# A change to a kernel

A Trainium2 kernel in Tile. Each change is traced through the code before it is run; then its result is given, and at the end why.

## The inputs

From the reference program:

~~~python
D_MODEL = 1024
BATCH = 1
SEQ = 256
DEPTH = 2
GRID_W = 64
CTX_LEN = 256
HEAD_DIM = 128
FNET_GROUPS = 4
FNET_GROUP_DIM = 64
FNET_WIDTH = FNET_GROUPS * FNET_GROUP_DIM
GQA_Q_HEADS = 6
GQA_KV_HEADS = 2
GQA_GROUP = GQA_Q_HEADS // GQA_KV_HEADS
AB_IN_WIDTH = FNET_WIDTH + (GQA_Q_HEADS + 2 * GQA_KV_HEADS) * HEAD_DIM
AB_OUT_WIDTH = FNET_WIDTH + GQA_Q_HEADS * HEAD_DIM
ROPE_THETA = 10000.0
Q_BLOCK = 128
NA_HEADS = 8
NA_WIDTH = NA_HEADS * HEAD_DIM
NA_KH = 8
NA_KW = 16
NA_ROWS_PER_BLOCK = Q_BLOCK // GRID_W
NEG_INF = -1e30
N_EXPERTS = 64
TOP_K = 8
EXPERT_DIM = 256
SHARED_DIM = 256
ROUTE_SCALE = 2.5
MOE_BLOCK = 128
DN_ALPHA = (2 * DEPTH) ** 0.25
DN_BETA = (8 * DEPTH) ** -0.25
N_EVEN = (DEPTH + 1) // 2
N_ODD = DEPTH // 2
LN_EPS = 1e-6
RMS_EPS = 1e-6
kernel_name = "hybrid_fourier_gqa_natten_moe_deepnorm"
_drawn_inputs = setup_inputs
def setup_inputs(seed: int = 0) -> dict:
    key = jax.random.key(seed)
    ks = iter(jax.random.split(key, 32))
    D = D_MODEL
    def nrm(shape, scale):
        return jax.random.normal(next(ks), shape, jnp.float32) * scale
    return {
        "x": nrm((BATCH, SEQ, D), 1.0),
        "c": nrm((BATCH, D), 1.0),
        "ctx": nrm((BATCH, CTX_LEN, D), 1.0),
        "c_ctx": nrm((D,), 1.0),
        "w_mod": nrm((DEPTH, D, 6 * D), 0.5 * D ** -0.5),
        "b_mod": nrm((DEPTH, 6 * D), 0.02),
        "ln1_g": 1.0 + nrm((DEPTH, D), 0.05),
        "ln1_b": nrm((DEPTH, D), 0.02),
        "ln2_g": 1.0 + nrm((DEPTH, D), 0.05),
        "ln2_b": nrm((DEPTH, D), 0.02),
        "ab_w_in": nrm((N_EVEN, D, AB_IN_WIDTH), D ** -0.5),
        "ab_w_fnet": nrm((N_EVEN, FNET_GROUPS, FNET_GROUP_DIM, FNET_GROUP_DIM), FNET_GROUP_DIM ** -0.5),
        "ab_q_norm": 1.0 + nrm((N_EVEN, HEAD_DIM), 0.05),
        "ab_k_norm": 1.0 + nrm((N_EVEN, HEAD_DIM), 0.05),
        "ab_w_out": nrm((N_EVEN, AB_OUT_WIDTH, D), AB_OUT_WIDTH ** -0.5 * DN_BETA),
        "na_w_in": nrm((N_ODD, D, 3 * NA_WIDTH), D ** -0.5),
        "na_rpb": nrm((N_ODD, NA_HEADS, 2 * NA_KH - 1, 2 * NA_KW - 1), 0.5),
        "na_w_out": nrm((N_ODD, NA_WIDTH, D), NA_WIDTH ** -0.5 * DN_BETA),
        "moe_w_router": nrm((DEPTH, D, N_EXPERTS), D ** -0.5),
        "moe_bias": nrm((DEPTH, N_EXPERTS), 0.01),
        "moe_w_gate": nrm((DEPTH, N_EXPERTS, D, EXPERT_DIM), D ** -0.5),
        "moe_w_up": nrm((DEPTH, N_EXPERTS, D, EXPERT_DIM), D ** -0.5),
        "moe_w_down": nrm((DEPTH, N_EXPERTS, EXPERT_DIM, D), EXPERT_DIM ** -0.5 * DN_BETA),
        "sh_w_gate": nrm((DEPTH, D, SHARED_DIM), D ** -0.5),
        "sh_w_up": nrm((DEPTH, D, SHARED_DIM), D ** -0.5),
        "sh_w_down": nrm((DEPTH, SHARED_DIM, D), SHARED_DIM ** -0.5 * DN_BETA),
    }
def setup_inputs(seed=0):
    import zlib
    import numpy as np
    out = dict(_drawn_inputs(seed))
    spreads = {}
    factors = {'ctx': 3.64, 'ab_q_norm': 8.0, 'ab_k_norm': 8.0, 'na_rpb': 8.0}
    for name, (base, spread) in spreads.items():
        noise = np.random.default_rng([zlib.crc32(name.encode()), seed]).standard_normal(out[name].shape)
        drawn = base * np.exp(spread * noise) if base else spread * noise
        out[name] = __import__('jax').numpy.asarray(drawn.astype(out[name].dtype))
    for name, factor in factors.items():
        out[name] = (out[name] * factor).astype(out[name].dtype)
    return out
~~~

## The kernel

This version passes the check below. Parts that the changes do not touch are left out, as marked.

~~~python
# ... lines 1 to 5 stand in the diff
from concourse import mybir
from concourse.bass import ds
from concourse._compat import with_exitstack
F32 = mybir.dt.float32
F32R = mybir.dt.float32r
BF = mybir.dt.bfloat16
I32 = mybir.dt.int32
AF = mybir.ActivationFunctionType
OP = mybir.AluOpType
AX = mybir.AxisListType
PSUM = bass.MemoryType.PSUM
DRAM = bass.MemoryType.DRAM
D = 1024
NTOK = 256
HD = 128
NE = 64
NJ = 8
FF = 256
ALPHA = 4.0 ** 0.25
EPS = 1e-6
SCALE = HD ** -0.5
RSCALE = 2.5
FAR = 4096.0
MAXB = 96
NK4 = 13
GRP = 2
SG = 8
class Plan:
    def __init__(self, layer):
        self.rank, self.cap, self.jobs = [], [], []
        if layer == 0:
            self.ahead = 3
            self.tail = 0
            by = {}
            d = self.ahead
            for lanes, n in ((5, 2), (4, 6), (3, 25), (2, 27), (1, 1)):
                by[lanes] = list(range(d, d + n))
# ... lines 43 to 54 stand in the diff
                k = min(range(3), key=lambda i: (done[i] + 0.5) / n[i])
                done[k] += 1
                if k == 0:
                    self.single(self.col(by[4].pop(0), 4))
                elif k == 1:
                    a, b, c = self.col(by[3].pop(0), 3), self.col(by[3].pop(0), 3), self.col(by[2].pop(0), 2)
                    self.jobs.append([(a, 0, 3, 0), (b, 3, 1, 0)])
                    self.jobs.append([(b, 0, 2, 32), (c, 2, 2, 0)])
                else:
                    self.pair(by[2].pop(0), by[2].pop(0))
            a, b = self.col(by[3].pop(0), 3), self.col(by[1].pop(0), 1)
            self.jobs.append([(a, 0, 3, 0), (b, 3, 1, 0)])
        else:
            self.ahead = 4
            self.pair(0, 1)
            self.pair(2, 3)
            big, rest = list(range(4, 9)), list(range(9, 63))
            for k in range(32):
                if k % 6 == 2:
                    self.single(self.col(big.pop(0), 4))
                elif rest:
                    self.pair(rest.pop(0), rest.pop(0))
            while rest:
                self.pair(rest.pop(0), rest.pop(0))
            self.single(self.col(63, 4))
        assert sorted(self.rank) == list(range(NE))
    def col(self, rank, lanes):
        self.rank.append(rank)
        self.cap.append(32 * lanes)
        return len(self.rank) - 1
    def single(self, c):
        self.jobs.append([(c, 0, 4, 0)])
    def pair(self, r0, r1):
        self.jobs.append([(self.col(r0, 2), 0, 2, 0), (self.col(r1, 2), 2, 2, 0)])
PLANS = [Plan(0), Plan(1)]
NJOB = [len(p.jobs) for p in PLANS]
@with_exitstack
def tile_block(ctx: ExitStack, tc: tile.TileContext, I, out):
    nc = tc.nc
    V, A, G, T, S = nc.vector, nc.scalar, nc.gpsimd, nc.tensor, nc.sync
    const = ctx.enter_context(tc.tile_pool(name="const", bufs=1))
    wp = ctx.enter_context(tc.tile_pool(name="wp", bufs=1))
    keep = ctx.enter_context(tc.tile_pool(name="keep", bufs=1))
    pp = ctx.enter_context(tc.tile_pool(name="pp", bufs=8, space=PSUM))
    dp = ctx.enter_context(tc.tile_pool(name="dp", bufs=1, space=DRAM))
    def bank(dt=F32):
        return pp.tile([128, 512], dt, name="bank", tag="bank")
    def w16(shape, name="w16", dt=F32):
        return wp.tile(shape, dt, name=name, tag="w16", bufs=4)
    def w8(shape, name="w8"):
        return wp.tile(shape, F32, name=name, tag="w8", bufs=3)
    def k4(shape, name="k4", dt=F32):
        return keep.tile(shape, dt, name=name, tag="k4", bufs=NK4)
    def k2(shape, name="k2", dt=F32):
        return keep.tile(shape, dt, name=name, tag="k2", bufs=5)
    def t8(shape, name="t8", dt=F32R):
        return keep.tile(shape, dt, name=name, tag="t8", bufs=4)
# ... lines 112 to 119 left out
        T.matmul(p, xh, wh, start=first, stop=False)
        T.matmul(p, xl, wh, start=False, stop=False)
        T.matmul(p, xh, wl, start=False, stop=last)
    class Stream:
        def __init__(self, ahead):
            self.items, self.n_load, self.n_work, self.ahead = [], 0, 0, ahead
        def add(self, load, work):
            self.items.append([load, work, None])
        def tick(self, n=1):
            for _ in range(n):
                if self.n_work == len(self.items):
                    return
                while self.n_load < min(self.n_work + self.ahead, len(self.items)):
                    it_ = self.items[self.n_load]
                    it_[2] = it_[0]()
                    self.n_load += 1
                it_ = self.items[self.n_work]
# ... lines 137 to 139 left out
        def drain(self):
            self.tick(len(self.items))
    ident = const.tile([128, 128], F32, name="ident")
    S.dma_start(ident, I["ident"])
    xt = []
    for t in range(4):
        x = k4([128, D], f"x{t}")
        src = I["x"] if t < 2 else I["ctx"]
        S.dma_start(x, src[0, (t % 2) * 128:(t % 2) * 128 + 128, :])
        xt.append(x)
    acc = {}
    cc = const.tile([16, 128], F32, name="cc")
    S.dma_start(cc[0:8], I["c"].rearrange("o (j p) -> (o j) p", p=128))
    S.dma_start(cc[8:16], I["c_ctx"].rearrange("(j p) -> j p", p=128))
    it = const.tile([128, 512], F32, name="it")
    G.iota(it, pattern=[[1, 512]], base=-int(FAR), channel_multiplier=0, allow_small_or_imprecise_dtypes=True)
    ib = const.tile([128, 160], BF, name="ib")
# ... lines 157 to 159 left out
    pid = const.tile([128, 1], F32, name="pid")
    G.iota(pid, pattern=[[1, 1]], base=0, channel_multiplier=1, allow_small_or_imprecise_dtypes=True)
    dif = k2([128, 128], "dif")
    G.iota(dif, pattern=[[1, 128]], base=0, channel_multiplier=-1, allow_small_or_imprecise_dtypes=True)
    ub = const.tile([128, 128], BF, name="ub")
    V.tensor_scalar(ub, dif, 0.0, None, op0=OP.is_gt)
    uinc = const.tile([64, 64], F32, name="uinc")
    V.tensor_scalar(uinc, dif[:64, :64], 0.0, None, op0=OP.is_ge)
    onesb = const.tile([128, 128], BF, name="onesb")
    V.memset(onesb, 1.0)
# ... lines 170 to 173 left out
    rkc, rko, capr, jmask = [], [], [], []
    for l, pl in enumerate(PLANS):
        r = const.tile([64, 2], F32, name=f"rkc{l}")
        V.tensor_scalar(r[:, 0:1], pid[:64], pl.ahead - 0.5, float(NE), op0=OP.is_gt, op1=OP.mult)
        V.tensor_scalar(r[:, 1:2], pid[:64], pl.ahead - 0.5, 1e6, op0=OP.is_lt, op1=OP.mult)
        V.tensor_sub(r[:, 1:2], r[:, 1:2], pid[:64])
        rkc.append(r)
    sel = const.tile([128, 2], F32, name="sel")
    S.dma_start(sel, I["sel"])
# ... lines 183 to 185 left out
    T.transpose(b0[:, :16], cc, ident[:16, :16])
# ... lines 187 to 190 left out
    def columns(src, name):
        t = const.tile([8, 128], F32, name=name + "r")
        S.dma_start(t, src.rearrange("(j p) -> j p", p=128))
        p = bank()
        T.transpose(p[:, :8], t, ident[:8, :8])
# ... lines 196 to 203 left out
    def mod_columns(l, raw, s, p):
        m = k2([128, 512], "mods")
# ... lines 206 to 210 left out
    def mod_bias(l):
        return columns(I["b_mod"][l, 0:D], f"bsh{l}"), columns(I["b_mod"][l, D:2 * D], f"bsc{l}")
    def mod_affine(l, raw, bsh, bsc):
        a = const.tile([128, NJ, 2], F32, name=f"acol{l}")
        b = const.tile([128, NJ, 2], F32, name=f"bcol{l}")
        V.tensor_add(b, raw[:, 0], bsh[:, :, None].to_broadcast([128, NJ, 2]))
        V.tensor_scalar(bsc, bsc, 1.0, None, op0=OP.add)
        V.tensor_add(a, raw[:, 1], bsc[:, :, None].to_broadcast([128, NJ, 2]))
        if l:
            g = columns(I["ln2_g"][l - 1], f"lg{l}")
            be = columns(I["ln2_b"][l - 1], f"lb{l}")
            tb = const.tile([128, NJ, 2], F32, name=f"tb{l}")
            V.tensor_mul(tb, a, be[:, :, None].to_broadcast([128, NJ, 2]))
            V.tensor_add(b, b, tb)
            V.tensor_mul(a, a, g[:, :, None].to_broadcast([128, NJ, 2]))
        acol[l], bcol[l] = a, b
    MODROW = {"g1": 0, "B2": 1, "A2": 2, "g2": 3, "lg": 4, "lb": 5}
    mwt = I["w_mod"].rearrange("l (j p) n -> l p j n", p=128)
    def mod_stream(st, l, slices, mp, raw=None):
        stt = {}
        def finish():
# ... lines 232 to 235 left out
            for sx in range(2):
                r = slice(8 * sx, 8 * sx + 8)
                G.dma_start(bm[r], I["b_mod"][l, 2 * D:].rearrange("(q j p) -> j q p", q=4, p=128))
                for q, nm in enumerate(("ln1_g", "ln1_b")):
                    G.dma_start(ln[r, q], I[nm][l].rearrange("(j p) -> j p", p=128))
            V.tensor_add(m, m, bm)
            V.tensor_scalar(m[:, 2], m[:, 2], 1.0, None, op0=OP.add)
# ... lines 243 to 245 left out
            V.tensor_scalar(ln, ln, ALPHA, None, op0=OP.mult)
# ... lines 247 to 277 left out
    def modrow(l, nm, s):
        return rows(rowsd[l, MODROW[nm], s], 128)
# ... lines 280 to 300 left out
    def softmax(p, nk, mixp, scale, bias=None):
        ps = k2([128, 512], "ps")
# ... lines 303 to 321 left out
    def project(w, out_mm, tick, n=4):
        ps = [bank() for _ in range(n)]
        for jj in range(0, NJ, 2):
# ... lines 325 to 358 left out
    def mixer_ab(mp, st, raw1):
# ... lines 360 to 378 left out
        for q, nm in enumerate(("ab_q_norm", "ab_k_norm")):
# ... lines 380 to 422 left out
        for n in (2, 1, 0):
            ps = project(ws[n], token_major(h), lambda: (st.tick(2), pend.pop(0)() if pend else None))
            for t in range(4):
# ... lines 426 to 429 left out
                elif n == 2:
                    A.copy(vf[1][:, t], ps[t][:, 256:])
                A.copy(pj[:, :nh * 128], ps[t][:, c0:c0 + nh * 128])
                pend.append(lambda pj=pj, t=t, n=n, nh=nh: heads(pj[:, :nh * 128], t, int(n == 2), (0, 2, 6)[n], nh))
        for f in pend:
            f()
        yh, yl = [[t8([128, 4, 512], "yT") for _ in range(2)] for _ in range(2)]
        dft = k4([128, 2, 512], "dft")
        S.dma_start(dft, I["dft"].rearrange("(t p) n -> p t n", p=128))
        cd = mp.tile([64, 2, 64], F32, name="cd")
        G.dma_start(cd, I["dftc"].rearrange("k a b -> a k b"))
        wf = mp.tile([64, 4, 64], F32, name="wf")
        G.dma_start(wf, I["ab_w_fnet"][0].rearrange("g a b -> a g b"))
# ... lines 443 to 474 left out
        def attend(h, s, t, ps):
# ... lines 476 to 479 left out
            transpose_P(ps, n * 128, PT, t * 128)
# ... lines 481 to 486 left out
            j, sl = 2 + h, slice(s * 256, s * 256 + 256)
            split(yh[j // 4][:, j % 4, sl], yl[j // 4][:, j % 4, sl], p[:, :256])
        units = [(h, s, t) for h in (2, 3, 4, 5, 0, 1) for s in range(2) for t in range(2)]
        extra = {2: lambda: fourier_a(0), 5: lambda: fourier_b(0), 8: lambda: fourier_a(1), 11: lambda: fourier_b(1)}
        sms = {}
        for i in range(len(units) + 2):
            if i < len(units):
                sms[i] = score(*units[i])
# ... lines 495 to 497 left out
            if i >= 2:
                attend(*units[i - 2], sms.pop(i - 2))
        return (lambda q, j, sl: (yh, yl)[q][j // 4][:, j % 4, sl]), wo
    def mixer_na(mp):
        W = I["na_w_in"][0].rearrange("(j p) n -> p j n", p=128)
        def load(c):
            w = w16([128, NJ, 512])
            S.dma_start(w, W[:, :, c * 512:c * 512 + 512])
# ... lines 506 to 508 left out
        for t in range(2):
            b = w8([128, 8, 256], name="bias")
            S.dma_start(b, I["na_bias"][t])
            bt.append(b)
        h = make_hT(1)
        yT = [k4([128, 4, 256], "yT") for _ in range(2)]
        kv, qT = {}, {}
        def fill(n, tick):
            kv[n] = w16([128, 8, 512], "kv")
            qT[n] = k4([128, 4, 256], "qT")
            wk, wq, wv = ws.pop(n)
            ps = project(wk, channel_major(h, 512), tick)
            for i in range(4):
                A.copy(kv[n][:, i], ps[i])
            if n == 0:
                ws[1] = [load(3)]
            ps = project(wq, channel_major(h, 256), tick)
            for i in range(4):
                A.activation(qT[n][:, i], ps[i][:, :256], AF.Copy, scale=SCALE)
            if n == 0:
                ws[1].append(load(1))
            ps = project(wv, token_major(h), tick)
            for i in range(4):
                A.copy(kv[n][:, 4 + i], ps[i])
            if n == 0:
                ws[1].append(load(5))
# ... lines 535 to 539 left out
        def attend(n, hh, t, ps):
# ... lines 541 to 543 left out
            transpose_P(ps, 512, PT, t * 128)
# ... lines 545 to 550 left out
        def attention(n):
            units = [(n, hh, t) for hh in range(4) for t in range(2)]
            sms = {}
            for i in range(len(units) + 2):
                if i < len(units):
                    sms[i] = score(*units[i])
                if i >= 2:
                    attend(*units[i - 2], sms.pop(i - 2))
                yield
        fill(0, lambda: None)
        g = attention(0)
        fill(1, lambda: next(g, None))
        for _ in g:
            pass
        wo = []
        for n in range(2):
            w = w16([128, NJ, 512])
            S.dma_start(w, I["na_w_out"][0].rearrange("(j p) n -> p j n", p=128)[:, :, n * 512:n * 512 + 512])
            wo.append(w)
# ... lines 570 to 573 left out
        pos_ = [[bank(), bank()] for _ in range(2)]
        todo = [(t, n, j) for t in range(2) for n in range(2) for j in range(4)]
        for _ in attention(1):
            for _ in range(2):
                if todo:
                    part(*todo.pop(0))
        for a_ in todo:
            part(*a_)
        def out_of(t):
            for n in range(2):
                for j in range(4, 8):
                    part(t, n, j)
            return pos_[t]
        return out_of
    def norm_h2(l, t, ps, rw_, mp):
        g1, A2, B2, lg, lb = rw_
        x = xt[t]
        for n in range(2):
            sl = slice(n * 512, n * 512 + 512)
            tmp = k2([128, 512], "tmp")
            V.tensor_mul(tmp, ps[n], g1[:, sl])
            V.scalar_tensor_tensor(x[:, sl], x[:, sl], ALPHA, tmp, op0=OP.mult, op1=OP.add)
        normalize(x, mp)
        h2 = k4([128, D], "h2")
        V.tensor_mul(h2, x, A2)
        hp = k4([128, NJ, 128], "hp")
        V.tensor_add(hp.rearrange("t j p -> t p j"), h2.rearrange("t (p j) -> t p j", j=NJ),
                     B2.rearrange("t (p j) -> t p j", j=NJ))
        G.tensor_mul(x, x, lg)
        G.tensor_add(x, x, lb)
        S.dma_start(h2d[t * 128:t * 128 + 128, :], hp.rearrange("t j p -> t (j p)"))
        if l == 0:
            S.dma_start(xd[t * 128:t * 128 + 128, :], x)
        return hp
    def transpose_h2(hp):
        hT = k4([128, NJ, 128], "h2T")
        for q in range(2):
            p = bank()
            for j in range(4):
                T.transpose(p[:, j * 128:j * 128 + 128], hp[:, q * 4 + j], ident)
            A.copy(hT[:, q * 4:q * 4 + 4], p.rearrange("p (j q) -> p j q", j=4))
        return hT
    h2d = dp.tile([512, D], F32, name="h2d")
    xd = dp.tile([512, D], F32, name="xd")
    def moe(l, out_of, nt, mp):
        n2 = nt * 128
        pl = PLANS[l]
        NS = pl.ahead
        def load_gu(g_ap, u_ap):
            w = w16([128, 2, NJ, FF])
            S.dma_start(w[:, 0], g_ap.rearrange("o (p j) n -> p (o j) n", j=NJ))
            S.dma_start(w[:, 1], u_ap.rearrange("o (p j) n -> p (o j) n", j=NJ))
            return w
        def load_dn(d_ap):
# ... lines 628 to 637 stand in the diff
        S.dma_start(cst, I[f"cols{l}"])
        jm = mp.tile([128, NJOB[l], 3], F32, name="jm")
        S.dma_start(jm, I[f"jmask{l}"])
        rw = k2([128, NJ, NE], "rw")
        S.dma_start(rw, I["moe_w_router"][l].rearrange("(p j) n -> p j n", j=NJ))
        rb = mp.tile([128, NE], F32, name="rb")
        S.dma_start(rb, bass.AP(tensor=I["moe_bias"].tensor, offset=I["moe_bias"][l].offset, ap=[[0, 128], [1, NE]]))
        sh = []
        for nm in ("sh_w_gate", "sh_w_up"):
            w = w8([128, NJ, FF])
            S.dma_start(w, I[nm][l].rearrange("(p j) n -> p j n", j=NJ))
            sh.append(w)
        shared = [[lambda j: sh[0][:, j, :], lambda j: sh[1][:, j, :]], load_dn(I["sh_w_down"][l:l + 1])]
        M = mp.tile([128, nt, NE], BF, name="M")
        wT = k2([64, 4, 128], "wT")
        h2T = []
        def route(t, hp):
            h2T.append(transpose_h2(hp))
# ... lines 656 to 662 stand in the diff
            t8_ = mp.tile([128, 8], F32, name="t8_", tag="t8_", bufs=2)
            V.max(out=t8_, in_=se)
            mr = mp.tile([128, NE], F32, name="mr", tag="mr")
            V.match_replace(out=mr, in_to_replace=t8_, in_values=se, imm_value=-1e30)
            V.tensor_tensor(M[:, t], mr, se, op=OP.not_equal)
            ss = mp.tile([128, 2], F32, name="ss", tag="ss", bufs=2)
# ... lines 669 to 714 stand in the diff
                o = p[:, t * NE:t * NE + NE]
                for u in range(t):
                    T.matmul(o, onesb, m[:, u], start=u == 0, stop=False)
# ... lines 718 to 733 stand in the diff
        tok = mp.tile([128, njob], F32, name="tok")
        idx = mp.tile([128, njob], I32, name="idx")
        def slot_info(sl, w_, t_, i_):
            V.reduce_sum(w_, sl[:, :, 0:3], axis=AX.X)
            V.tensor_add(t_, sl[:, :, 3], sl[:, :, 4])
            V.tensor_scalar(i_, t_, FAR, None, op0=OP.add)
        def slots(j0):
            j1 = min(j0 + SG, njob)
            n = j1 - j0
            p = bank()
            for j in range(j0, j1):
                c0 = min(sg_[0] for sg_ in jobs[j])
                for t in range(nt):
                    oh = mp.tile([128, 128], BF, name="oh", tag="oh", bufs=3)
                    for c, lane, m, off in jobs[j]:
                        V.tensor_scalar(oh[:, 32 * lane:32 * (lane + m)], ib[:, off:off + 32 * m], pos[:, t, c:c + 1],
# ... lines 750 to 755 stand in the diff
                         jm[:, j0:j1, None, :].to_broadcast([128, n, 5, 3]))
            V.reduce_sum(sl[:, :n], sm[:, :n], axis=AX.X)
            slot_info(sl[:, :n], wsl[:, j0:j1], tok[:, j0:j1], idx[:, j0:j1])
        def act(p, w):
            a = mp.tile([128, FF], F32, name="a", tag="k1", bufs=4)
            s = mp.tile([128, FF], F32, name="s", tag="k1", bufs=4)
            A.activation(s, p[:, :FF], AF.Silu)
            V.scalar_tensor_tensor(a, s, w, p[:, FF:], op0=OP.mult, op1=OP.mult)
            return a
        def act_T(a, passes):
            pt = bank()
            for j in range(2):
                T.transpose(pt[:, j * 128:j * 128 + 128], a.rearrange("s (p j) -> s j p", j=2)[:, j], ident)
            src = pt[:, :256].rearrange("p (j s) -> p j s", j=2)
            if passes == 4:
                aT = mp.tile([128, 2, 128], F32, name="aT", tag="k1", bufs=4)
                A.copy(aT, src)
                return aT
            hl = [mp.tile([128, 2, 128], F32R, name="aT" + n, tag="k1", bufs=4) for n in "hl"]
            split(hl[0], hl[1], src)
            return hl
        def act_mul(p, w, passes):
            return act_T(act(p, w), passes)
        def segments(segs):
            if len(segs) == 1:
                return [(0, slice(0, 128), {})]
            out = []
            for k, (c, lane, m, off) in enumerate(segs):
                w = 2 if all(sg_[1] % 2 == 0 and sg_[2] % 2 == 0 for sg_ in segs) else 1
                for i in range(lane, lane + m, w):
                    out.append((k, slice(32 * i, 32 * (i + w)), {"tile_position": (0, 32 * i)}))
            return out
        def gate_up(xT, ws, segs):
            p = bank()
            for q in range(len(ws[0][0])):
                c = slice(0, 512) if len(ws[0][0]) == 1 else slice(q * FF, q * FF + FF)
                for j in range(NJ):
                    for k, sl, kw in segments(segs):
                        T.matmul(p[sl, c], xT[:, j, sl], ws[k][0][q](j), start=j == 0, stop=j == NJ - 1, **kw)
            return p
        def down(aT, ws, segs):
            ps = []
            for n in range(2):
                p = bank()
                for j in range(2):
                    for k, sl, kw in segments(segs):
                        T.matmul(p[sl], aT[:, j, sl], ws[k][1][:, j, n * 512:n * 512 + 512], start=j == 0,
                                 stop=j == 1, **kw)
                ps.append(p)
            return ps
        def gate_up3(x, w):
            p = bank()
            for jj in range(0, NJ, 2):
                wh, wl = w_parts([128, 2, 2, FF], w[2][:, :, jj:jj + 2, :])
                for j in range(2):
                    J = jj + j
                    mm3(p, x[0][:, J, :], x[1][:, J, :], wh[:, :, j, :], wl[:, :, j, :], J == 0, J == NJ - 1)
            return p
        def down3(aT, w):
            ps = [bank(), bank()]
            for j in range(2):
                wh, wl = w_parts([128, D], w[1][:, j, :])
                for n in range(2):
# ... lines 819 to 831 stand in the diff
        def gather(x, idx_col):
            G.indirect_dma_start(out=x, out_offset=None, in_=h2d[:n2, :],
                                 in_offset=bass.IndirectOffsetOnAxis(ap=idx_col, axis=0),
                                 bounds_check=n2 - 1, oob_is_err=False)
        def slots_T(x, passes):
            if passes == 3:
                xT = [k4([128, NJ, 128], "xT", F32R) for _ in range(2)]
            else:
                xT = k4([128, NJ, 128], "xT")
            for q in range(2):
                p = bank()
                for j in range(4):
                    T.transpose(p[:, j * 128:j * 128 + 128], x[:, (q * 4 + j) * 128:(q * 4 + j) * 128 + 128], ident)
                src = p.rearrange("p (j s) -> p j s", j=4)
                if passes == 3:
                    split(xT[0][:, q * 4:q * 4 + 4], xT[1][:, q * 4:q * 4 + 4], src)
                else:
                    A.copy(xT[:, q * 4:q * 4 + 4], src)
            return xT
        def place(ps, t_col):
            yy = t8([128, 2, D], "yy")
            ss = k2([128, 512], "ss", F32R)
            for n in range(2):
                r = slice(n * 512, n * 512 + 512)
                split(yy[:, 0, r], yy[:, 1, r], ps[n])
            V.tensor_scalar(ss[:, :n2], it[:, :n2], t_col, None, op0=OP.is_equal)
            return yy, ss
        def scatter(grp):
            for t in range(nt):
                for n in range(2):
                    r = slice(n * 512, n * 512 + 512)
                    p = bank()
                    for k, (yy, ss) in enumerate(grp):
                        for q in range(2):
                            T.matmul(p, ss[:, t * 128:t * 128 + 128], yy[:, q, r], start=k == 0 and q == 0,
# ... lines 867 to 873 stand in the diff
        p = bank()
        for t in range(nt):
            T.matmul(p[:NE, 0:1], OV[:, t], onesb[:, 0:1], start=t == 0, stop=t == nt - 1)
        tm = mp.tile([64, 4], F32, name="tm")
        for k in range(4):
            V.tensor_scalar(tm[:, k:k + 1], p[:NE, 0:1], k * 128.0, None, op0=OP.is_gt)
        V.reduce_sum(rk[:, 3:4], tm, axis=AX.X)
        p = bank()
        T.matmul(p[:NE, 0:1], uinc, rk[:, 3:4], start=True, stop=True)
        T.matmul(p[:, 1:2], onesf[:NE, :], rk[:, 3:4], start=True, stop=True)
        V.tensor_copy(rk[:, 4:5], p[:NE, 0:1])
        V.tensor_sub(rk[:, 5:6], rk[:, 4:5], rk[:, 3:4])
        nbk = mp.tile([1, 1], I32, name="nbk")
        V.tensor_copy(nbk, p[0:1, 1:2])
        ind = k2([64, 2, MAXB], "ind")
        for k in range(2):
            V.tensor_scalar(ind[:, k], i96, rk[:, 4 + k:5 + k], None, op0=OP.is_ge)
        V.tensor_sub(ind[:, 1], ind[:, 1], ind[:, 0])
        p = bank()
        T.matmul(p[:, 0:MAXB], rk[:, 2:3].to_broadcast([64, 128]), ind[:, 1], start=True, stop=True)
        T.matmul(p[:, 128:128 + MAXB], rk[:, 3:4].to_broadcast([64, 128]), ind[:, 0], start=True, stop=True)
        T.matmul(p[:, 256:256 + MAXB], pid[:64].to_broadcast([64, 128]), ind[:, 1], start=True, stop=True)
        blk = mp.tile([1, 2, MAXB], I32, name="blk")
        V.tensor_copy(blk[:, 0], p[0:1, 0:MAXB])
        V.tensor_copy(blk[:, 1], p[0:1, 256:256 + MAXB])
        nbase = mp.tile([128, MAXB], F32, name="nbase")
        V.tensor_scalar(nbase, it[:, :MAXB], FAR, None, op0=OP.add)
        V.tensor_sub(nbase, nbase, p[:, 128:128 + MAXB])
        V.tensor_scalar(nbase, nbase, 128.0, None, op0=OP.mult)
        passes = [3 if l == 0 and len(sg_) == 1 else 4 for sg_ in jobs]
        for j in range(2):
# ... lines 905 to 917 stand in the diff
                if j + 2 < njob:
                    gather(xgs[j % 2], idx[:, j + 2:j + 3])
                if j + 1 < njob:
                    xT = slots_T(xgs[(j + 1) % 2], passes[j + 1])
                for _ in range(n_piece // 2):
                    next(sc, None)
                aT = act_T(a, passes[j])
# ... lines 925 to 932 stand in the diff
                        pass
                    sc, grp = scatter(grp), []
            for _ in sc:
                pass
        n_blk = nc.values_load(nbk[0:1, 0:1], min_val=0, max_val=MAXB)
        with tc.For_i(0, n_blk) as i:
            ecol = mp.tile([1, 2], I32, name="ecol", tag="ecol")
            V.tensor_copy(ecol, blk[:, :, ds(i, 1)].rearrange("a b c -> a (b c)"))
            e = ds(S.value_load(ecol[:, 0:1], min_val=0, max_val=NE - 1), 1)
            r = ds(V.value_load(ecol[:, 1:2], min_val=0, max_val=NE - 1), 1)
            wg = load_gu(I["moe_w_gate"][l, e], I["moe_w_up"][l, e])
            w = [[lambda j: wg[:, :, j, :]], load_dn(I["moe_w_down"][l, e])]
            pc = mp.tile([128, nt], F32, name="pc", tag="pc")
            V.tensor_scalar(pc, opos[:, :, r].rearrange("p t o -> p (t o)"), nbase[:, ds(i, 1)], None,
                            op0=OP.subtract)
            wc = mp.tile([128, nt, 5], BF, name="wc", tag="wc")
            V.tensor_copy(wc, wt[:, :, r, :].rearrange("p t o k -> p t (o k)"))
            p = bank()
            for t in range(nt):
                oh = mp.tile([128, 128], BF, name="oh", tag="oh", bufs=3)
                V.tensor_scalar(oh, ib[:, :128], pc[:, t:t + 1], None, op0=OP.is_equal)
                T.matmul(p[:, :5], oh, wc[:, t, :], start=t == 0, stop=t == nt - 1)
            w1 = mp.tile([128, 1], F32, name="w1", tag="w1")
            t1 = mp.tile([128, 1], F32, name="tk1", tag="tk1")
            i1 = mp.tile([128, 1], I32, name="i1", tag="i1")
# ... lines 958 to 961 left out
            p = gate_up(slots_T(xgs[0], 4), [w], [0])
            for _ in scatter([place(down(act_mul(p, w1, 4), [w], [0]), t1)]):
                pass
    def finish(l, nt, mp):
        for t in range(nt):
            if l == 0:
                xt[t] = k4([128, D], f"xr{t}")
                S.dma_start(xt[t], xd[t * 128:t * 128 + 128, :])
            x = xt[t]
            if t % 2 == 0:
                g2 = modrow(l, "g2", t // 2)
# ... lines 973 to 975 left out
    def ln2_affine(l):
        lg, lb = rows(I["ln2_g"][l], 128), rows(I["ln2_b"][l], 128)
        for t in range(2):
            G.tensor_mul(xt[t], xt[t], lg)
            G.tensor_add(xt[t], xt[t], lb)
# ... lines 981 to 983 left out
    mp = mix0.enter_context(tc.tile_pool(name="mix0", bufs=1))
# ... lines 985 to 987 left out
    def out0(t):
        ps = [bank(), bank()]
        sl = slice(t * 128, t * 128 + 128)
        for j in range(NJ):
            for n in range(2):
                mm3(ps[n], yT(0, j, sl), yT(1, j, sl), wo[n][0][:, j], wo[n][1][:, j], j == 0, j == NJ - 1)
        return ps
    mix0.close()
    with tc.tile_pool(name="moe0", bufs=1) as mp:
        moe(0, out0, 4, mp)
        finish(0, 4, mp)
    with tc.tile_pool(name="mix1", bufs=1) as mp:
        out1 = mixer_na(mp)
        ln2_affine(0)
    with tc.tile_pool(name="moe1", bufs=1) as mp:
# ... lines 1003 to 1005 left out
        for t in range(2):
            S.dma_start(out[0, t * 128:t * 128 + 128, :], xt[t])
def _shape_constants():
    c = {"ident": np.eye(128, dtype=np.float32)}
# ... lines 1010 to 1013 left out
    for l, pl in enumerate(PLANS):
# ... lines 1015 to 1018 left out
        m = np.zeros((128, len(pl.jobs), 3), np.float32)
        for j, segs in enumerate(pl.jobs):
            c0 = min(s[0] for s in segs)
            for col, lane, n, _ in segs:
                m[32 * lane:32 * (lane + n), j, col - c0] = 1.0
# ... lines 1024 to 1029 left out
    for h, pos in ((0, t // 64), (1, t % 64)):
        ang = (pos.astype(np.float32)[:, None] * inv).astype(np.float64)
# ... lines 1032 to 1055 left out
_INS = ["x", "c", "ctx", "c_ctx", "w_mod", "b_mod", "ln1_g", "ln1_b", "ln2_g", "ln2_b", "ab_w_in", "ab_w_fnet",
        "ab_q_norm", "ab_k_norm", "ab_w_out", "na_w_in", "na_w_out", "moe_w_router", "moe_bias", "moe_w_gate",
        "moe_w_up", "moe_w_down", "sh_w_gate", "sh_w_up", "sh_w_down"]
def kernel(**inputs):
    import concourse.bacc as bacc
    from concourse.bass_utils import run_bass_kernel_spmd
# ... lines 1062 to 1065 left out
    arrays, I = {}, {}
    for n, a in host.items():
        arrays[f"in_{n}_dram"] = a
        I[n] = nc.dram_tensor(f"in_{n}_dram", a.shape, mybir.dt.from_np(a.dtype), kind="ExternalInput").ap()
    out = nc.dram_tensor("out_0_dram", (1, NTOK, D), F32, kind="ExternalOutput").ap()
    with tile.TileContext(nc) as tc:
        tile_block(tc, I, out)
    r = run_bass_kernel_spmd(nc, [arrays], core_ids=[0])
    return r.results[0]["out_0_dram"]
~~~

## The check

Each version is built for the chip and then run in the instruction-level simulator with its race detector on. The run must end, and the outputs must be finite and agree with the reference within bounds. A version can fail by a data race, a semaphore race, a deadlock, NaN or inf, wrong values, a read of memory that it has not written, or a refusal by the build. The simulator fills memory that was never written with NaN and refuses most reads of bytes that still belong to an earlier tile. Tile gives a tile its slot at its first write; tiles of one tag take their slots in the order in which the code first writes them, while other ready work may be reordered; a deadlock over slots is found when the kernel is built. The race detector takes semaphore waits and drains, with what follows from them, as order. Queue order serves between TensorE's matmuls and transposes, except in the row-tile case below; on another engine it does not order a compute instruction's write after an earlier compute instruction's read, whatever the distance. It also counts as data races, when nothing orders them, two engines on one PSUM bank and 32-partition quadrant, reads included; two matmuls from different row tiles of one tiling mode into one bank and quadrant; and two Pool instructions in which different Q7 cores both read or both write the same 16 partitions, the cores being counted from each operand's start partition. A wait on an engine's compute instruction covers its earlier compute instructions. Most reads of SBUF or PSUM bytes last written under another tensor's name are refused, padding included.

## Change 1, to the kernel above

~~~diff
--- before.py
+++ after.py
@@ -1,5 +1,6 @@
 import math
 from contextlib import ExitStack
+from itertools import chain
 import numpy as np
 import concourse.bass as bass
 import concourse.tile as tile
@@ -43,12 +44,11 @@
                 d += n
             for e in range(self.ahead):
                 self.single(self.col(e, 4))
-            a, b = (self.col(by[5].pop(0), 5) for _ in range(2))
-            c = self.col(by[2].pop(), 2)
-            self.single(a)
-            self.single(b)
-            self.jobs.append([(a, 0, 1, 128), (b, 1, 1, 128), (c, 2, 2, 0)])
-            units = [["big"] * 6, ["trio"] * 12, ["pair"] * 7]
+            for _ in range(2):
+                a, b = self.col(by[5].pop(0), 5), self.col(by[3].pop(0), 3)
+                self.single(a)
+                self.jobs.append([(a, 0, 1, 128), (b, 1, 3, 0)])
+            units = [["big"] * 6, ["trio"] * 11, ["pair"] * 8]
             n = [len(u) for u in units]
             done = [0, 0, 0]
             for _ in range(sum(n)):
@@ -628,10 +628,8 @@
             w = w8([128, 2, D])
             S.dma_start(w, d_ap.rearrange("o (p j) n -> p (o j) n", j=2))
             return w
-        def expert(r):
-            e = slice(r, r + 1)
-            if r >= NS:
-                e = ds(S.value_load(ordi[0:1, r:r + 1], min_val=0, max_val=NE - 1), 1)
+        def expert(c):
+            e = ds(S.value_load(ordi[0:1, c:c + 1], min_val=0, max_val=NE - 1), 1)
             w = load_gu(I["moe_w_gate"][l, e], I["moe_w_up"][l, e])
             return [[lambda j, w=w: w[:, :, j, :]], load_dn(I["moe_w_down"][l, e]), w]
         cst = mp.tile([128, 2, NE], F32, name="cst")
@@ -656,7 +654,7 @@
             p = bank()
             for j in range(NJ):
                 T.matmul(p[:, :NE], h2T[t][:, j], rw[:, j, :], start=j == 0, stop=j == NJ - 1)
-            sg = mp.tile([128, NE], F32, name="sg", tag="sg")
+            sg = mp.tile([128, NE], F32, name="sg", tag="sg", bufs=2)
             A.activation(sg, p[:, :NE], AF.Sigmoid)
             se = mp.tile([128, NE], F32, name="se", tag="se")
             V.tensor_add(se, sg, rb)
@@ -669,46 +667,20 @@
             V.scalar_tensor_tensor(sg, sg, 1.0, M[:, t], op0=OP.mult, op1=OP.mult, accum_out=ss[:, 0:1])
             V.reciprocal(ss[:, 1:2], ss[:, 0:1])
             V.tensor_scalar(sg, sg, ss[:, 1:2], RSCALE, op0=OP.mult, op1=OP.mult)
-            p = bank()
-            T.transpose(p[:NE, :128], sg, ident)
+            sgs[t] = sg
+        def route_T(t):
+            p = bank()
+            T.transpose(p[:NE, :128], sgs.pop(t), ident)
             A.copy(wT[:, t], p[:NE, :128])
-        hps = {}
-        rw_ = {}
-        lgb = [modrow(l, nm, 0) for nm in ("lg", "lb")]
+        sgs = {}
+        rk = mp.tile([64, 8], F32, name="rk")
+        ordi = mp.tile([1, 64], I32, name="ordi")
+        wt = mp.tile([128, nt, NE + 2, 5], BF, name="wt")
+        pos = mp.tile([128, nt, NE], F32, name="pos")
+        V.memset(wt[:, :, NE:, :], 0.0)
         for t in range(nt):
-            if t % 2 == 0:
-                rw_ = [modrow(l, nm, t // 2) for nm in ("g1", "A2", "B2")] + lgb
-            ps = out_of(t)
-            if t:
-                route(t - 1, hps.pop(t - 1))
-            hps[t] = norm_h2(l, t, ps, rw_, mp)
-        route(nt - 1, hps.pop(nt - 1))
-        rk = mp.tile([64, 8], F32, name="rk")
-        p = bank()
-        for t in range(nt):
-            T.matmul(p[:NE, 0:1], M[:, t], onesb[:, 0:1], start=t == 0, stop=t == nt - 1)
-        V.scalar_tensor_tensor(rk[:, 0:1], p[:NE, 0:1], rkc[l][:, 0:1], rkc[l][:, 1:2], op0=OP.mult, op1=OP.add)
-        p = bank()
-        T.transpose(p[:NE, :NE], rk[:, 0:1].to_broadcast([64, 64]), ident[:64, :64])
-        perm = mp.tile([64, 64], F32, name="perm")
-        gt = perm
-        V.tensor_scalar(gt, p[:NE, :NE], rk[:, 0:1], None, op0=OP.is_gt)
-        V.reduce_sum(rk[:, 1:2], gt, axis=AX.X)
-        V.tensor_scalar(perm, cst[:64, 0], rk[:, 1:2], None, op0=OP.is_equal)
-        p = bank()
-        T.matmul(p[0:1, 0:64], pid[:64], perm, start=True, stop=True)
-        T.matmul(p[:64, 64:65], perm, pid[:64], start=True, stop=True)
-        ordi = mp.tile([1, 64], I32, name="ordi")
-        V.tensor_copy(ordi, p[0:1, 0:64])
-        V.tensor_copy(rk[:, 2:3], p[:64, 64:65])
-        wt = mp.tile([128, nt, NE + 2, 5], BF, name="wt")
-        wr = k2([128, nt, NE], "wr")
-        pos = mp.tile([128, nt, NE], F32, name="pos")
-        p = bank()
-        for t in range(nt):
-            T.matmul(p[:, t * NE:t * NE + NE], wT[:, t], perm, start=True, stop=True)
-        V.tensor_copy(wr, p[:, :nt * NE].rearrange("p (t e) -> p t e", t=nt))
-        V.tensor_scalar(M, wr, 0.0, None, op0=OP.is_gt)
+            V.tensor_copy(wt[:, t, :NE, 3], pid.to_broadcast([128, NE]))
+            V.memset(wt[:, t, :NE, 4], t * 128.0 - FAR)
         def running(dst, m):
             p = bank()
             for t in range(nt):
@@ -718,16 +690,39 @@
                 T.matmul(o, ub, m[:, t], start=t == 0, stop=True)
             V.scalar_tensor_tensor(dst, p[:, :nt * NE].rearrange("p (t e) -> p t e", t=nt), 1.0, m,
                                    op0=OP.add, op1=OP.mult)
-        running(pos, M)
-        V.memset(wt[:, :, NE:, :], 0.0)
-        V.tensor_copy(wt[:, :, :NE, 0], wr)
-        V.tensor_sub(wr, wr, wt[:, :, :NE, 0])
-        V.tensor_copy(wt[:, :, :NE, 1], wr)
-        V.tensor_sub(wr, wr, wt[:, :, :NE, 1])
-        V.tensor_copy(wt[:, :, :NE, 2], wr)
-        for t in range(nt):
-            V.tensor_copy(wt[:, t, :NE, 3], pid.to_broadcast([128, NE]))
-            V.memset(wt[:, t, :NE, 4], t * 128.0 - FAR)
+        def ranks():
+            p = bank()
+            for t in range(nt):
+                T.matmul(p[:NE, 0:1], M[:, t], onesb[:, 0:1], start=t == 0, stop=t == nt - 1)
+            V.scalar_tensor_tensor(rk[:, 0:1], p[:NE, 0:1], rkc[l][:, 0:1], rkc[l][:, 1:2], op0=OP.mult, op1=OP.add)
+            route_T(nt - 1)
+            yield
+            p = bank()
+            T.transpose(p[:NE, :NE], rk[:, 0:1].to_broadcast([64, 64]), ident[:64, :64])
+            perm = mp.tile([64, 64], F32, name="perm")
+            V.tensor_scalar(perm, p[:NE, :NE], rk[:, 0:1], None, op0=OP.is_gt)
+            V.reduce_sum(rk[:, 1:2], perm, axis=AX.X)
+            V.tensor_scalar(perm, cst[:64, 0], rk[:, 1:2], None, op0=OP.is_equal)
+            yield
+            p = bank()
+            T.matmul(p[0:1, 0:64], pid[:64], perm, start=True, stop=True)
+            T.matmul(p[:64, 64:65], perm, pid[:64], start=True, stop=True)
+            V.tensor_copy(ordi, p[0:1, 0:64])
+            V.tensor_copy(rk[:, 2:3], p[:64, 64:65])
+            wr = k2([128, nt, NE], "wr")
+            p = bank()
+            for t in range(nt):
+                T.matmul(p[:, t * NE:t * NE + NE], wT[:, t], perm, start=True, stop=True)
+            V.tensor_copy(wr, p[:, :nt * NE].rearrange("p (t e) -> p t e", t=nt))
+            V.tensor_scalar(M, wr, 0.0, None, op0=OP.is_gt)
+            V.tensor_copy(wt[:, :, :NE, 0], wr)
+            V.tensor_sub(wr, wr, wt[:, :, :NE, 0])
+            V.tensor_copy(wt[:, :, :NE, 1], wr)
+            V.tensor_sub(wr, wr, wt[:, :, :NE, 1])
+            V.tensor_copy(wt[:, :, :NE, 2], wr)
+            yield
+            running(pos, M)
+            yield
         jobs = pl.jobs
         njob = len(jobs)
         wsl = mp.tile([128, njob], F32, name="wsl")
@@ -750,6 +745,8 @@
                                         None, op0=OP.is_equal)
                     T.matmul(p[:, (j - j0) * 15:(j - j0) * 15 + 15], oh, wt[:, t, c0:c0 + 3, :],
                              start=t == 0, stop=t == nt - 1)
+                if j < j1 - 1:
+                    yield
             sm = mp.tile([128, SG, 5, 3], F32, name="sm", tag="sm", bufs=1)
             sl = mp.tile([128, SG, 5], F32, name="sl", tag="sl", bufs=1)
             V.tensor_mul(sm[:, :n], p[:, :n * 15].rearrange("p (j c k) -> p j k c", c=3, k=5),
@@ -819,13 +816,49 @@
                     r = slice(n * 512, n * 512 + 512)
                     mm3(ps[n], aT[0][:, j, :], aT[1][:, j, :], wh[:, r], wl[:, r], j == 0, j == 1)
             return ps
-        slots(0)
         one = onesf[:, 0:1]
-        for t in range(nt):
-            aT = act_mul(gate_up(h2T[t], [shared], [0]), one, 4)
+        def shared_expert(t):
+            p = gate_up(h2T[t], [shared], [0])
+            a = act(p, one)
+            yield
+            aT = act_T(a, 4)
+            yield
             acc[t] = k4([128, D], f"acc{t}")
             for n, p in enumerate(down(aT, [shared], [0])):
                 V.tensor_copy(acc[t][:, n * 512:n * 512 + 512], p)
+        hps = {}
+        rw_ = {}
+        lgb = [modrow(l, nm, 0) for nm in ("lg", "lb")]
+        for t in range(nt):
+            if t % 2 == 0:
+                rw_ = [modrow(l, nm, t // 2) for nm in ("g1", "A2", "B2")] + lgb
+            ps = out_of(t)
+            if t:
+                route(t - 1, hps.pop(t - 1))
+            if t > 1:
+                route_T(t - 2)
+            hps[t] = norm_h2(l, t, ps, rw_, mp)
+        if nt > 1:
+            route_T(nt - 2)
+        have = {}
+        for c in range(min(NS, 4)):
+            w = load_gu(I["moe_w_gate"][l, c:c + 1], I["moe_w_up"][l, c:c + 1])
+            have[c] = [[lambda j, w=w: w[:, :, j, :]], None, w]
+        fill = (x for t in range(nt) for x in chain(shared_expert(t), [None]))
+        for _ in range(2 if nt == 4 else 1):
+            next(fill)
+        route(nt - 1, hps.pop(nt - 1))
+        next(fill)
+        next(fill)
+        for _ in ranks():
+            next(fill, None)
+        g = slots(0)
+        for _ in g:
+            pass
+        for c in have:
+            have[c][1] = load_dn(I["moe_w_down"][l, c:c + 1])
+        for _ in fill:
+            pass
         xgs = [k4([128, D], f"xg{i}") for i in range(2)]
         for x in xgs:
             V.memset(x, 0.0)
@@ -867,7 +900,7 @@
                                      stop=k == len(grp) - 1 and q == 1)
                     V.tensor_add(acc[t][:, r], acc[t][:, r], p)
                     yield
-        OV = mp.tile([128, nt, NE], BF, name="OV")
+        OV = M
         opos = mp.tile([128, nt, NE], F32, name="opos")
         V.tensor_tensor(OV, pos, cst[:, None, 1].to_broadcast([128, nt, NE]), op=OP.is_gt)
         running(opos, OV)
@@ -905,13 +938,14 @@
             gather(xgs[j], idx[:, j:j + 1])
         grp, sc = [], iter(())
         n_piece = -(-2 * nt // GRP)
-        have = {}
+        more = iter(())
         with tc.manual_schedule(engines={mybir.EngineType.SP, mybir.EngineType.PE}):
             xT = slots_T(xgs[0], passes[0])
             for j in range(njob):
                 segs = jobs[j]
-                have = {c: have.get(c) or expert(c) for c in sorted(sg_[0] for sg_ in segs)} | \
-                    {c: w for c, w in have.items() if any(c == sg_[0] for jj in jobs[j:] for sg_ in jj)}
+                for sg_ in segs:
+                    if sg_[0] not in have:
+                        have[sg_[0]] = expert(sg_[0])
                 ws = [have[sg_[0]] for sg_ in segs]
                 p = gate_up3(xT, ws[0]) if passes[j] == 3 else gate_up(xT, ws, segs)
                 a = act(p, wsl[:, j:j + 1])
@@ -925,8 +959,10 @@
                 for _ in range(n_piece - n_piece // 2):
                     next(sc, None)
                 ps = down3(aT, ws[0]) if passes[j] == 3 else down(aT, ws, segs)
-                if j % SG == SG // 2 and j - j % SG + SG < njob:
-                    slots(j - j % SG + SG)
+                if j % SG == 0 and j + SG < njob:
+                    more = slots(j + SG)
+                next(more, None)
+                next(more, None)
                 grp.append(place(ps, tok[:, j:j + 1]))
                 if len(grp) == GRP or j == njob - 1:
                     for _ in sc:
~~~

### Trace

1. Hunks in order.
 - An `itertools.chain` import.
 - `Plan(0)`: the two 5-lane ranks each get a `single` and a job shared with a 3-lane rank; trios 12→11, pairs 7→8.
 - `expert(c)` loses its static branch.
 - `sg` gets `bufs=2`; `route` stores `sgs[t]`, and the new `route_T` transposes it into `wT`.
 - The routing block becomes the generator `ranks()`. `rk`, `ordi`, `wt`, `pos` are made earlier, and the constant parts of `wt` are filled early.
 - `slots` becomes a generator holding one bank across yields.
 - The shared expert becomes a generator. `load_gu` for the first columns and `load_dn` (tag `w8`) are hoisted.
 - `OV = M`.
 - The job loop fills `have` on demand and steps `more` twice per job.

2. Plan counts. 5-lane ranks: 2 popped of 2. 4-lane: 6 of 6. 3-lane: 2 + 11·2 + 1 = 25 of 25. 2-lane: 11 + 8·2 = 27 of 27. 1-lane: 1 of 1. With 3 ahead the total is 64, so `assert sorted(self.rank) == list(range(NE))` holds. Jobs: 3+4+6+22+8+1 = 44; the old list gives 3+3+6+24+7+1 = 44. The loop runs `sum(n)` = 25 as before.

3. Does the new job `[(a, 0, 1, 128), (b, 1, 3, 0)]` cover its lanes? Rows 0..31 use `ib[:, 128:160]`, the last of 160 columns; rows 32..127 use `ib[:, 0:96]`. All of `oh` is written. b is column a+1, so `col - c0` is 0 or 1, inside the 3 columns of `jmask`. Capacities are 160 = 128+32 and 96. `segments` picks w=1 and gives column tiles 0, 32, 64, 96, all with full K, so no second row tile enters a bank. Each `first_mm` clears only its own quadrant, as the Trainium skill's PSUM page states, so the four interleaved groups stay independent.

4. Columns against experts. For layer 0, `single(self.col(e, 4))` gives columns 0..2 to ranks 0..2. For layer 1, `pair(0,1)` and `pair(2,3)` give columns 0..3. The hoisted loads cover `min(NS,4)` = 3 and 4, so `expert(c)` is reached only for c ≥ NS, where the old code also read `ordi`. Entries kept in `have` are Python references; slot release follows accesses. Column a's weights are last read in job 4, and expert b's load follows job 0's release.

5. `sg` with two slots, nt=4. At t=1: route(0). At t=2: route(1), then route_T(0). At t=3: route(2) takes sg0's slot, then route_T(1). After the loop: route_T(2), then route(3); `ranks` runs route_T(3). With nt=2: route(0), route_T(0), route(1), route_T(1). Each pop meets a stored entry, and no third `sg` is written before the first one's transpose stands in the code. `wT[:, t]` is complete before the `wT[:, t], perm` matmuls.

6. The `fill` generator: three steps per t (gate and act; act_T; down and acc).
 - nt=4: two steps before route(3) read only `h2T[0]`. Two more finish t=0 and start t=1. The four yields of `ranks` carry it through act_T of t=2. The remaining four steps come after `slots(0)`. `h2T[3]` is read only after route(3).
 - nt=2: one step, route(1), two steps finish t=0, three steps finish t=1, and the fourth `next(fill, None)` is harmless. The bare `next(fill)` calls number 3 of 6, so no StopIteration.
 - `one`, `gate_up`, `act_T`, `down`, `shared` are all defined before the first step.

7. Slot order of shared tags. `k4`: h2T(nt-1) is still written before acc0, with nothing new between, so that order is the old one. `k1` with 4 slots holds a, s and aT at most across a yield. `k2`: `rw`, `wT`, `tmp`, `wr` fit five slots. In `mp`, `sg` adds 256 bytes and the removed `OV` frees 512 for nt=4 and 256 for nt=2, so space does not grow.

8. `w16`: the hoisted gate/up loads stand after the last `out_of`. Layer 0 needs 3 slots and layer 1 needs 4 of 4; earlier holders such as `wo` are last read in `out_of(nt-1)`. No later w16 write is required to free them.

9. `w8` has 3 slots, filled by `sh[0]`, `sh[1]` and the shared down weights. In layer 0, `load_dn` for columns 0..2 is written before the last four `fill` steps, whose matmuls read those tiles. Is that a cycle? The remaining steps use PE, ScalarE, VectorE, `k1`, `k4` and banks; none needs `w8` or an SP DMA. They can run while SP waits, the three slots fall free, and dn0..dn2 follow. It closes as a stall.

10. Layer 1 writes four down loads into three slots. dn0..dn2 fill them; dn3 must wait until job 0's `down` releases dn0 (or dn1). Job 0 uses columns 0 and 1 only. Its inputs are `xgs` gathered by GpSimd, `idx`, `wsl` and gate/up 0 and 1, none queued on SP behind dn3. Job 1's `down` needs dn2 and dn3, and dn3 is by then free to go. The first SP work in the region is column 4's load at job 2. No data or queue cycle exists. What remains is that dn3 stands outside `tc.manual_schedule(engines={SP, PE})` while its slot is freed inside. Were the region a barrier for everything before it, this would deadlock; the printed lines only show an order for SP and PE, and PE's order up to job 0's `down` does not wait on dn3. The old code made the same wait from inside the region. This is a residual risk, not a finding.

11. The `slots` generator. A group of n jobs has n−1 yields and finishes on the n-th `next`. Started at j=0 for jobs 8..15, two steps per job finish it at job 3. The first reader is `gather(..., idx[:, j + 2:j + 3])` at job 6. Middle: j=16 finishes 24..31 at job 19, read at 22. Last: j=32 starts slots(40) with n=4, done at job 33. Layer 1 has 2+32+1 = 35 jobs; j=24 starts slots(32), n=3. The old `more` is exhausted before each reassignment.

12. Does the bank held by `slots` harm PSUM? It pins one of 8. A job iteration holds at most the gate bank, two transpose banks, a scatter bank and two down banks, each evacuated by engines that need no later PE work. Yields fall between complete accumulation groups, and other work goes to other banks, so no clear hits an open group.

13. `OV = M`: first `running(pos, M)` reads M on PE and in `scalar_tensor_tensor`; then `V.tensor_tensor(OV, pos, ...)` overwrites it. Same tile, so the write-after-read dependencies are tracked. Later readers want the overflow mask: `running(opos, OV)` and the count matmul. Shape and dtype are equal. `slots` reads `pos`, not M.

14. `ranks` and early `wt`. Fields 3 and 4 and the two pad columns are written early, fields 0..2 in `ranks`, disjoint and all before `slots(0)`. `ordi` and `rk[:, 2:3]` are written before `expert` and `ind`. `perm` is read by both matmul sets before its scope ends. No operand puts GpSimd on PSUM.

15. Weighing. Counts, lanes, read timings and aliases all close. The riskiest new access is the fourth `load_dn` of layer 1, closed by job 0 needing only columns 0 and 1 (`self.pair(0, 1)`); a builder deadlock there is the one remaining alternative. The forecast is a pass.

Verdict before the run: it passes the check (chance of passing: 77 in 100).

### Result

The version passed the check.

## Why change 1 passed

A near version read memory that it had not written, or went out of bounds:

~~~text
RuntimeError: Attempt to read data for sbuf tensor idx_1904 (id: 312) accessed memory that's potentially conflicting with
  - bmt_1724 (line 235, id: 274)
~~~

From that version to this one:

~~~diff
--- before.py
+++ after.py
@@ -963,4 +963,5 @@
                     more = slots(j + SG)
                 next(more, None)
+                next(more, None)
                 grp.append(place(ps, tok[:, j:j + 1]))
                 if len(grp) == GRP or j == njob - 1:
~~~

The easiest place to break was the spread-out `slots` generator. It yields `if j < j1 - 1`, so a group of eight jobs takes eight `next` calls, and only during the eighth does `slot_info` write `idx[:, j0:j1]`. `more = slots(j + SG)` starts at job 0 for columns 8..15. The first reader is `gather(xgs[j % 2], idx[:, j + 2:j + 3])` at job 6, which stands before that job's `next` calls.

With two calls per job the generator ends at job 3, three jobs ahead of the reader.

The near version has one call per job. Only six have run when job 6 reads column 8, and the eighth comes at job 7, after that job has also read column 9. Those `idx` columns had not been written, so their bytes still belonged to `bmt_1724`. That matches the refused read of `idx_1904`. The message names no job or column, so job 6 is likely, from the count. `wsl` and `tok` for column 8 are read only at job 8 and would have been ready.

The rule is that, for most reads of SBUF or PSUM, a tile's bytes must be written under its own name before they are read. It comes from the check and the message. The write must stand earlier in the code than the read, and the second `next(more, None)` puts it there.

On a chip. No chip run of this version is shown, and a pass in the simulator leaves that open.

The trace in hindsight. Step 11 decided it: "finish it at job 3", read first at job 6; recounted, that holds, as do 19 against 22, and 33.

Step 12 is false in "two transpose banks": a job requests three, two in `slots_T` and one in `act_T`, and layer 0 steps up to four scatter banks. The build found no cycle over the eight banks.

Step 10 left open a slot deadlock on the fourth `load_dn` of layer 1; the pass settles that Tile builds it. Step 9's stall is settled likewise. The `k2` claim in step 7 rests partly on left-out lines.

To carry over. When a block is turned into a generator stepped inside a loop, count the steps until its final writes and compare with the earliest iteration that reads them, including reads that look ahead such as `idx[:, j + 2:j + 3]`.
